# A change to a kernel

A Trainium2 kernel in raw Bass. Each change is traced through the code before it is run; then its result is given, and at the end why.

## The inputs

From the reference program:

~~~python
D_MODEL = 1024
BATCH = 1
SEQ = 512
DEPTH = 2
N_A_LAYERS = DEPTH // 2
N_B_LAYERS = DEPTH - N_A_LAYERS
GDN_HEADS = 8
GDN_DK = 128
GDN_DV = 128
D_QK = GDN_HEADS * GDN_DK
D_VA = GDN_HEADS * GDN_DV
GDN_CONV_CH = 2 * D_QK + D_VA
GDN_IN = 2 * D_QK + 2 * D_VA + 2 * GDN_HEADS
CONV_WIDTH = 4
CHUNK = 64
MLA_HEADS = 8
Q_LORA = 512
KV_LORA = 256
D_NOPE = 128
D_ROPE = 64
D_V = 128
ROPE_THETA = 10000.0
Q_BLOCK = 128
N_EXPERTS = 64
TOP_K = 8
N_GROUPS = 8
TOPK_GROUPS = 4
D_EXPERT = 256
D_SHARED = 256
ROUTED_SCALE = 2.5
EXPERT_BLOCK = 128
DN_ALPHA = (2 * DEPTH) ** 0.25
DN_BETA = (8 * DEPTH) ** -0.25
EPS = 1e-6
LN_EPS = 1e-5
F32 = jnp.float32
kernel_name = 'yoco_gdn_mla_moe_deepnorm'
~~~

The reference program's inputs, by name, type and shape:

~~~text
x: float32 [1, 512, 1024]
a_w_in: float32 [1, 1024, 4112]
a_conv_w: float32 [1, 4, 3072]
a_A_log: float32 [1, 8]
a_dt_bias: float32 [1, 8]
a_onorm_w: float32 [1, 128]
a_w_out: float32 [1, 1024, 1024]
b_w_dq: float32 [1, 1024, 512]
b_qnorm_w: float32 [1, 512]
b_w_uq: float32 [1, 512, 1536]
b_w_o: float32 [1, 1024, 1024]
kv_w_dkv: float32 [1024, 320]
kv_norm_w: float32 [256]
kv_w_ukv: float32 [256, 2048]
ln1_g: float32 [2, 1024]
ln1_b: float32 [2, 1024]
ln2_g: float32 [2, 1024]
ln2_b: float32 [2, 1024]
moe_w_router: float32 [2, 1024, 64]
moe_router_bias: float32 [2, 64]
moe_w_gate: float32 [2, 64, 1024, 256]
moe_w_up: float32 [2, 64, 1024, 256]
moe_w_down: float32 [2, 64, 256, 1024]
moe_ws_gate: float32 [2, 1024, 256]
moe_ws_up: float32 [2, 1024, 256]
moe_ws_down: float32 [2, 256, 1024]
~~~

## The kernel

This version passes the check below. Parts that the changes do not touch are left out, as marked.

~~~python
from contextlib import ExitStack
import numpy as np
import concourse.bass as bass
from concourse import mybir
F32 = mybir.dt.float32
F32R = mybir.dt.float32r
U32 = mybir.dt.uint32
I32 = mybir.dt.int32
ALU = mybir.AluOpType
ACT = mybir.ActivationFunctionType
AX = mybir.AxisListType
P = 128
T = 512
TT = T // P
D = 1024
KD = D // P
H = 8
HG = 4
CHUNK = 64
CONV = 4
N_QKV = 3 * H
Q_LORA = 512
KQ = Q_LORA // P
KV_LORA = 256
KC = KV_LORA // P
D_ROPE = 64
RH = D_ROPE // 2
QH = P + D_ROPE
E = 64
GROUPS = 8
PER = E // GROUPS
TOP_GROUPS = 4
FE = 256
RING = 6
SLOTS_IN_RING = 12
EXPERT_SLOTS = ((0, 1, 2), (6, 7, 8), (3, 4, 5), (9, 10, 11))
UNIT = 2048
# ... lines 38 to 78 left out
        self.sem, self.base = sem, 0
def build(nc, a, out):
    ctx = ExitStack()
    with ctx:
        def sb(name, shape, dt=F32, scope=ctx):
            return scope.enter_context(nc.sbuf_tensor(name, shape, dt))
        def sem(name):
            return Count(ctx.enter_context(nc.semaphore(name)))
        def sb_both(name, shape, scope=ctx):
            with nc.sbuf_tensor(name + "_r", shape, F32R) as as_f32r:
                pass
            return sb(name, shape, scope=scope), as_f32r
        bank = [ctx.enter_context(nc.psum_tensor(f"bank{i}", [P, 512], F32)) for i in range(8)]
# ... lines 92 to 95 left out
        ring, ring_r = sb_both("ring", [P, SLOTS_IN_RING, UNIT])
# ... lines 97 to 104 left out
        def heads(ap):
            return ap.rearrange("p (h q) -> p h q", q=P)
        def after(c, n):
            later = Count(c.sem)
            later.base = c.base + n
            return later
# ... lines 111 to 121 left out
        qkv_w_hi = sem("qkv_w_hi")
        qkv_w_lo = sem("qkv_w_lo")
# ... lines 124 to 134 left out
        ukv_ready = sem("ukv_ready")
        uq_ready = sem("uq_ready")
# ... lines 137 to 195 left out
        UNIT_UKV = len(units)
        for j in range(2):
            add_unit(rows_kp(a["kv_w_ukv"], 1024 * j, 1024), 1024, ukv_ready, 8 * (j + 1), next_slot())
        UNIT_UQ = len(units)
# ... lines 200 to 202 left out
        def slot_of(n):
            return place[n][0]
# ... lines 205 to 209 left out
        def loaded(n):
            slot, turn_no, _ = place[n]
            done = sum(1 for m in in_slot[slot][:turn_no] if not isinstance(m, tuple))
            return slot_loaded[slot].sem, LOADED * (done + 1)
        def unit_cols(n):
            width = units[n][1]
            k = units[n][0].shape[1]
            return ring[:, slot_of(n), 0:k * width].rearrange("p (k c) -> p k c", c=width)
# ... lines 218 to 236 left out
        def unit_wait(eng, n):
            eng.wait_ge(*loaded(n))
# ... lines 239 to 350 left out
        z_used = sem("z_used")
# ... lines 352 to 369 left out
        def z_cols(n):
            half, k = divmod(n, KD)
            slot = slot_of(12 + 2 * half)
# ... lines 373 to 397 left out
        def dve_z_lo(v, n):
            v.wait_ge(qkv_w_hi.sem, qkv_w_hi.base + 2 * N_QKV + n + 1)
            high, low = z_parts(n)
            nc.vector.tensor_tensor(two_halves(low), z_cols(n), two_halves(high).bitcast(F32), ALU.subtract).then_inc(qkv_w_lo.sem, 1)
        with nc.Block(name="gdn_projections") as block:
# ... lines 403 to 410 left out
            def _(act):
# ... lines 412 to 415 left out
                for n in range(2 * TT):
                    tt, half = divmod(n, 2)
                    act.wait_ge(tr_ready.sem, tr_ready.base + n + 1)
                    k, tok = slice(4 * half, 4 * half + 4), slice(tt * P, (tt + 1) * P)
# ... lines 420 to 466 left out
            def _(pe):
# ... lines 468 to 509 left out
                for n in range(2 * KD):
                    half, k = divmod(n, KD)
                    pe.wait_ge(qkv_w_lo.sem, qkv_w_lo.base + 2 * N_QKV + n + 1)
                    for tt in range(TT):
                        if k == 0 and half == 0 and tt == TT - 1:
                            pe.wait_ge(conv_done.sem, conv_done.base + N_QKV - 2)
                        elif k == 0 and half == 1:
                            if tt < 2:
                                pe.wait_ge(conv_done.sem, conv_done.base + N_QKV - 1 + tt)
                            elif tt == TT - 1:
                                pe.wait_ge(z_done.sem, z_done.base + 1)
                        out, tok = z_bank(half, tt)[:, :], slice(tt * P, (tt + 1) * P)
                        wh, wl = z_parts(n)
# ... lines 523 to 527 left out
                        elif tt == TT - 1:
                            last.then_inc(z_used.sem, 1)
# ... lines 530 to 538 left out
            def _(v):
                for n in range(2 * TT):
                    tt, half = divmod(n, 2)
                    v.wait_ge(hT_hi.sem, hT_hi.base + n + 1)
                    k, tok = slice(4 * half, 4 * half + 4), slice(tt * P, (tt + 1) * P)
                    nc.vector.tensor_tensor(hT_l[:, k, tok], heads(bank[n % 2][:, :]), hT_h[:, k, tok].bitcast(F32), ALU.subtract).then_inc(tr_copied.sem, 1)
# ... lines 545 to 563 left out
                def norms():
                    v.wait_ge(sums_ready.sem, sums_ready.base + 2 * H + 1)
                    nc.vector.tensor_scalar(sum_cols[:, :, :], heads(bank[6][:, :])[:, :, 0:2 * H], 1.0, EPS, ALU.mult, ALU.add).then_inc(sums_copied.sem, 1)
# ... lines 567 to 606 left out
        core = ExitStack()
# ... lines 608 to 613 left out
        attnT, S = ([pair(f"{n}{b}_") for b in range(2)] for n in ("attnT", "S"))
# ... lines 615 to 622 left out
        (cols_ready, cols_exp, cols_copied, rows_ready, arg_done, sym_done, upper_done, kq_ready, kq_done, b_ready, w_scaled, diag_done,
         xy_done, mask_done, prod_ready, prod_copied, y_ready, y_copied, xy_ready, ktok_ready, k_scaled, v_scaled, q_decayed,
         uw_ready, uw_copied, ws_ready, vnew_done, scan_ready, state_decayed, state_done, o_copied) = core_sems.values()
# ... lines 626 to 635 left out
        def dve_gate(v, tt):
            o = v_tok[:, tt, :, :]
            v.wait_ge(gate_open.sem, gate_open.base + tt + 1)
            nc.vector.tensor_tensor(o, o, heads(z_gate[:, tt, :]), ALU.mult).then_inc(gated_ready.sem, 1)
# ... lines 640 to 661 left out
        with nc.Block(name="gdn_delta_rule") as block:
# ... lines 663 to 681 left out
            def _(pe):
# ... lines 683 to 693 left out
                def gate_rows(s):
                    tt, g, tok, b = tile(s)
# ... lines 696 to 698 left out
                def keys_queries(s, half):
                    tt, g, tok, b = tile(s)
# ... lines 701 to 710 left out
                def gain_rows(s):
                    tt, g, tok, b = tile(s)
# ... lines 713 to 718 left out
                def keys_T(s):
                    tt, g, tok, b = tile(s)
# ... lines 721 to 723 left out
                def product(s, level):
                    tt, g, tok, b = tile(s)
# ... lines 726 to 732 left out
                def transpose_X(s, level):
                    tt, g, tok, b = tile(s)
# ... lines 735 to 737 left out
                def inverse(s, level):
                    tt, g, tok, b = tile(s)
# ... lines 740 to 750 left out
                def values_keys(s):
                    tt, g, tok, b = tile(s)
# ... lines 753 to 759 left out
                def from_state(s, c):
                    tt, g, tok, b = tile(s)
# ... lines 762 to 778 left out
                def from_values(s, c):
                    tt, g, tok, b = tile(s)
# ... lines 781 to 818 left out
            def _(act):
                def decay(s):
                    tt, g, tok, b = tile(s)
# ... lines 822 to 835 left out
                for kind, (rows, b) in enumerate(((row_parts, bank[2]), (row_parts2, bank[6]))):
                    act.wait_ge(row_made.sem, row_made.base + kind + 1)
                    nc.scalar.copy(rows, heads(b[0:H, :])).then_inc(row_copied.sem, 1)
                for s in both(0):
                    decay(s)
                for tt in range(TT):
                    for level in range(LV):
                        for s in both(tt):
                            _, g, _, b = tile(s)
                            act.wait_ge(prod_ready.sem, prod_ready.base + lev(s, level, LV) + 1)
                            nc.scalar.copy(prod_vnew[g][:, :, :], heads(b[1][:, :])).then_inc(prod_copied.sem, 1)
                            if level > 0:
                                act.wait_ge(y_ready.sem, y_ready.base + lev(s, level - 1, LV - 1) + 1)
                                nc.scalar.copy(Y[g][:, :, :], heads(b[2][:, :])).then_inc(y_copied.sem, 1)
# ... lines 850 to 857 left out
                    for s in both(tt):
# ... lines 859 to 861 left out
                        nc.scalar.copy(v_tok[:, tt, HG * g:HG * g + HG, :], heads(b[1][:, :])).then_inc(uw_copied.sem, 1)
                    for c in range(2):
# ... lines 864 to 866 left out
                        for s in both(tt):
                            _, g, _, b = tile(s)
                            act.wait_ge(scan_ready.sem, scan_ready.base + ev(s, c) + 1)
                            nc.scalar.copy(v_tok[R, tt, HG * g:HG * g + HG, :], heads(b[3][R, :])).then_inc(o_copied.sem, 1)
            @block.vector
            def _(v):
                def decay_arg(s):
                    tt, g, tok, b = tile(s)
# ... lines 875 to 878 left out
                    nc.vector.tensor_tensor(sym[g], upper[g] if tt > 0 else heads(b[0][:, :]), per_head(gcol[:, tt, HG * g:HG * g + HG]), ALU.subtract).then_inc(arg_done.sem, 1)
                def decayed(s, half):
                    tt, g, tok, b = tile(s)
# ... lines 882 to 888 left out
                def weighted(s):
                    tt, g, tok, b = tile(s)
# ... lines 891 to 896 left out
                    nc.vector.tensor_tensor(sym[g], sym[g], per_head(k_gain[:, tt, HG * g:HG * g + HG]), ALU.mult).then_inc(w_scaled.sem, 1)
                def first_X(s):
                    tt, g, tok, b = tile(s)
# ... lines 900 to 905 left out
                def first_Y(s):
                    tt, g, tok, b = tile(s)
                    link(v, "dve", nc.vector.tensor_tensor(Y[g][:, :, :], sym[g], planes(C_MT), ALU.mult))
                    nc.vector.tensor_tensor(Y[g][:, :, :], diag[g], Y[g][:, :, :], ALU.subtract).then_inc(xy_done.sem, 1)
                def scale_keys(s):
                    tt, g, tok, b = tile(s)
# ... lines 912 to 915 left out
                    nc.vector.tensor_tensor(keg_wT[g][:, :, :], heads(b[0][:, :]), per_head(ecol[:, 0, tt, hs]), ALU.mult).then_inc(k_scaled.sem, 1)
# ... lines 917 to 936 left out
                for tt in range(TT):
                    for level in range(LV):
                        for s in both(tt):
                            _, g, _, b = tile(s)
                            v.wait_ge(xy_ready.sem, xy_ready.base + lev(s, level, LV) + 1)
                            if level < LV - 1:
                                nc.vector.tensor_tensor(X[g][:, :, :], X[g][:, :, :], heads(b[3][:, :]), ALU.subtract).then_inc(xy_done.sem, 1)
                            else:
                                nc.vector.tensor_tensor(Y[g][:, :, :], Y[g][:, :, :], heads(b[2][:, :]), ALU.subtract).then_inc(xy_done.sem, 1)
# ... lines 946 to 967 left out
                    for c in range(2):
                        R = slice(c * CHUNK, (c + 1) * CHUNK)
                        for s in both(tt):
                            _, g, _, b = tile(s)
                            v.wait_ge(ws_ready.sem, ws_ready.base + ev(s, c) + 1)
                            nc.vector.tensor_tensor(prod_vnew[g][R, :, :], v_tok[R, tt, HG * g:HG * g + HG, :], heads(b[0][R, :]), ALU.subtract).then_inc(vnew_done.sem, 1)
                        if tt + 1 < TT:
                            first_X(2 * tt + 2 + c)
                        for s in both(tt) if (tt, c) != (TT - 1, 1) else ():
# ... lines 977 to 979 left out
                            nc.vector.tensor_tensor(state[g][:, :, :], sdec[g], heads(b[1][:, :]), ALU.add).then_inc(state_done.sem, 1)
# ... lines 981 to 986 left out
            def _(pool):
                def mask(s, level):
                    tt, g, tok, b = tile(s)
# ... lines 990 to 996 left out
                def diagonal(s):
                    tt, g, tok, b = tile(s)
                    if tt > 0:
                        pool.wait_ge(w_scaled.sem, w_scaled.base + s + 1)
                    nc.gpsimd.tensor_tensor(diag[g], planes(C_ID), per_head(k_gain[:, tt, HG * g:HG * g + HG]), ALU.mult).then_inc(diag_done.sem, 1)
                def upper_part(s):
                    tt, g, tok, b = tile(s)
# ... lines 1004 to 1007 left out
                def scale_values(s):
                    tt, g, tok, b = tile(s)
                    hs = slice(HG * g, HG * g + HG)
                    nc.gpsimd.tensor_tensor(v_tok[:, tt, hs, :], v_tok[:, tt, hs, :], per_head(k_norm[:, tt, hs]), ALU.mult).then_inc(v_scaled.sem, 1)
                def decay_queries(s):
                    tt, g, tok, b = tile(s)
                    hs = slice(HG * g, HG * g + HG)
                    nc.gpsimd.tensor_tensor(qkT[:, hs, tok], qkT[:, hs, tok], eg_row[g][:, :, :], ALU.mult).then_inc(q_decayed.sem, 1)
# ... lines 1016 to 1025 left out
                for tt in range(TT):
# ... lines 1027 to 1042 left out
                    for c in range(2):
                        for s in both(tt) if (tt, c) != (TT - 1, 1) else ():
# ... lines 1045 to 1047 left out
                            nc.gpsimd.tensor_tensor(sdec[g], state[g][:, :, :], eg_last[:, tt % 2, g, :, c:c + 1].to_broadcast([P, HG, P]), ALU.mult).then_inc(state_decayed.sem, 1)
# ... lines 1049 to 1063 left out
        def mixer_out(name, layer, mix_h, mix_l, w_hi):
# ... lines 1065 to 1070 left out
            def w_cols(n):
                half, k = divmod(n, KD)
                slot = slot_of(u0 + 2 * half)
                return ring[:, slot:slot + 2, k * 256:(k + 1) * 256]
            def w_low(n):
                half, k = divmod(n, KD)
                slot = slot_of(u0 + 2 * half)
# ... lines 1078 to 1081 left out
            def act_w_hi(act, first, last):
                for n in range(first, last):
                    half, k = divmod(n, KD)
                    if k == 0:
                        unit_wait(act, u0 + 2 * half)
                        unit_wait(act, u0 + 2 * half + 1)
                    nc.scalar.copy(w_high(n).rearrange("p (u c) -> p u c", u=2), w_cols(n)).then_inc(w_hi_done.sem, 1)
            def w_lo(v, n):
                v.wait_ge(w_hi_done.sem, w_hi_done.base + n + 1)
                nc.vector.tensor_tensor(w_low(n), w_cols(n), w_high(n).rearrange("p (u c) -> p u c", u=2).bitcast(F32), ALU.subtract).then_inc(w_lo_done.sem, 1)
            with nc.Block(name=name) as block:
# ... lines 1093 to 1099 left out
                def _(pe):
                    if gated:
                        pe_gated(pe, 0)
                    for n in range(2 * TT):
# ... lines 1104 to 1108 left out
                        out, tok = bank[4 + n % 2][:, :], slice(tt * P, (tt + 1) * P)
                        for k in range(KD):
# ... lines 1111 to 1113 left out
                            wh, wl = w_high(m), w_low(m)
# ... lines 1115 to 1184 left out
        small_in.base = SMALL_0
# ... lines 1186 to 1191 left out
        w_hi_done = sem("w_hi_done")
        w_lo_done = sem("w_lo_done")
# ... lines 1194 to 1207 left out
        def act_gated_hi(act, tt):
            if tt == 0:
                act.wait_ge(onorm_in.sem, onorm_in.base + 16)
            for half in range(2):
                n = 2 * tt + half
                act.wait_ge(tr_ready.sem, tr_ready.base + n + 1)
                nc.scalar.activation(gated_h[:, half * 4:half * 4 + 4, tt * P:(tt + 1) * P], heads(bank[n % 2][:, :]), ACT.Copy, scale=onorm[:, 0:1]).then_inc(gated_hi.sem, 1)
        def dve_gated_lo(v, tt):
            for half in range(2):
                n = 2 * tt + half
                v.wait_ge(gated_hi.sem, gated_hi.base + n + 1)
                k, tok = slice(half * 4, half * 4 + 4), slice(tt * P, (tt + 1) * P)
                nc.vector.scalar_tensor_tensor(out=gated_l[:, k, tok], in0=heads(bank[n % 2][:, :]), scalar=onorm[:, 0:1], in1=gated_h[:, k, tok].bitcast(F32), op0=ALU.mult, op1=ALU.subtract).then_inc(tr_copied.sem, 1)
# ... lines 1221 to 1226 left out
        def moe(layer):
# ... lines 1228 to 1313 left out
            def pe_gate_up(pe, r, i, shared=False, halfway=lambda: None):
# ... lines 1315 to 1325 left out
                for k in range(KD):
# ... lines 1327 to 1331 left out
                    else:
# ... lines 1333 to 1335 left out
                        wh, wl = gu_h[:, c, :, part * FE:(part + 1) * FE], gu_l[:, c, :, part * FE:(part + 1) * FE]
                        nc.tensor.matmul(out, lhsT=xl, rhs=wh, start=k == 0, stop=False)
                        nc.tensor.matmul(out, lhsT=xh, rhs=wl, start=False, stop=False)
                        last = nc.tensor.matmul(out, lhsT=xh, rhs=wh, start=False, stop=k == KD - 1)
# ... lines 1340 to 1351 left out
            def pe_down(pe, r, i, shared=False):
# ... lines 1353 to 1361 left out
                elif m in (3, TT):
                    pe.wait_ge(sum_done.sem, sum_done.base + m)
                elif m > TT:
                    pe.wait_ge(y_done.sem, y_done.base + r + 4 * i)
                xh, xl, xf = hmT_h[:, m % 2, :], hmT_l[:, m % 2, :], hmT_f[:, m % 2, :]
                for half in range(2):
                    out, c = down_bank(m, half)[:, :], slice(half * 512, half * 512 + 512)
# ... lines 1369 to 1371 left out
                    last = nc.tensor.matmul(out, lhsT=xf, rhs=ring[:, down_slot, CH + half * 512:CH + half * 512 + 512], start=False, stop=True)
# ... lines 1373 to 1382 left out
            def act_rows_T(act, r, i):
                for half in range(2):
# ... lines 1385 to 1387 left out
                    nc.scalar.copy(xgT_h[:, r % 2, 4 * half:4 * half + 4, :], heads(bank[2 + half][:, :])).then_inc(xgT_hi.sem, 1)
            def act_gu_hi(act, r, i, parts):
                gate_slot, _, arrived = item_units(r, i, False)
                for c in parts:
# ... lines 1392 to 1395 left out
                    nc.scalar.copy(gu_h[:, c, :, :], gate_up_cols(gate_slot, c * CH // 2, CH // 2)).then_inc(gu_hi.sem, 1)
            def act_down_hi(act, r, i, shared=False):
# ... lines 1398 to 1401 left out
                nc.scalar.copy(down_h[:, :], ring[:, down_slot, 0:CH]).then_inc(down_hi.sem, 1)
# ... lines 1403 to 1408 left out
            def act_hm_T(act, r, i, shared=False):
# ... lines 1410 to 1413 left out
                nc.scalar.copy(hmT_h[:, m % 2, :], bank[4][:, 0:P])
                nc.scalar.copy(hmT_f[:, m % 2, :], bank[4][:, P:2 * P]).then_inc(hmT_hi.sem, 1)
# ... lines 1416 to 1465 left out
            def dve_index(v, done):
                nc.vector.tensor_scalar(index_all[:, :], bank[5][:, T // 2:T // 2 + E], -1.0, float(T), ALU.mult, ALU.add).then_inc(done.sem, 1)
# ... lines 1468 to 1474 left out
            def dve_rows_T(v, r, i):
                for half in range(2):
                    v.wait_ge(xgT_hi.sem, xgT_hi.base + 2 * r + 1 + half + 8 * i)
                    k = slice(4 * half, 4 * half + 4)
                    nc.vector.tensor_tensor(xgT_l[:, r % 2, k, :], heads(bank[2 + half][:, :]), xgT_h[:, r % 2, k, :].bitcast(F32), ALU.subtract).then_inc(xgT_copied.sem, 1)
            def dve_hm_T(v, r, i, shared=False):
                m = r if shared else TT + r
                v.wait_ge(hmT_hi.sem, hmT_hi.base + m + 1 + 4 * i)
                nc.vector.tensor_tensor(hmT_l[:, m % 2, :], bank[4][:, 0:P], hmT_h[:, m % 2, :].bitcast(F32), ALU.subtract).then_inc(hmT_copied.sem, 1)
            def dve_gu_lo(v, r, i, parts):
                gate_slot, _, _ = item_units(r, i, False)
                for c in parts:
                    v.wait_ge(gu_hi.sem, gu_hi.base + CH_GU * r + c + 1 + 4 * CH_GU * i)
                    nc.vector.tensor_tensor(gu_l[:, c, :, :], gate_up_cols(gate_slot, c * CH // 2, CH // 2), gu_h[:, c, :, :].bitcast(F32), ALU.subtract).then_inc(gu_lo.sem, 1)
            def dve_down_lo(v, r, i, shared=False):
# ... lines 1490 to 1492 left out
                nc.vector.tensor_tensor(down_l[:, :], ring[:, down_slot, 0:CH], down_h[:, :].bitcast(F32), ALU.subtract).then_inc(down_lo.sem, 1)
            def dve_sum(v, tt):
# ... lines 1495 to 1497 left out
                for half in range(2):
                    c = slice(half * 512, half * 512 + 512)
# ... lines 1500 to 1520 left out
            def dve_route(v, while_tokens_turn):
# ... lines 1522 to 1542 left out
                low = const[:, C_LOW, 0:GROUPS * GROUPS].unsqueeze(1).to_broadcast([P, TT, GROUPS * GROUPS])
# ... lines 1544 to 1546 left out
                L(tt_(flat_ties, flat_ties, low, ALU.mult))
# ... lines 1548 to 1551 left out
                L(nc.vector.tensor_scalar(group_score[:, :, :], group_tmp[:, :, :], 1.0, -NEG, ALU.subtract, ALU.mult))
# ... lines 1553 to 1590 left out
            def pool_gather(pool, r, i):
# ... lines 1592 to 1598 left out
                def move(n):
                    pool.indirect_dma_start(out=middle_rows(xg[r % 2], n), out_offset=None, in_=h_rows, in_offset=bass.IndirectOffsetOnAxis(ap=list_idx[0:n, r % 4:r % 4 + 1], axis=0),
                                                   bounds_check=T - 1, oob_is_err=False).then_inc(gathered[r % 2].sem, 16)
                pool_rows(pool, r, i, move)
            def pool_scatter(pool, r, i):
# ... lines 1604 to 1615 left out
                def move(n):
                    pool.indirect_dma_start(out=moe_sum, out_offset=bass.IndirectOffsetOnAxis(ap=out_idx[0:n, r % 2:r % 2 + 1], axis=0), in_=middle_rows(y[r % 2], n), in_offset=None,
                                                   bounds_check=T - 1, oob_is_err=False, compute_op=ALU.add).then_inc(scattered.sem, 16)
# ... lines 1619 to 1640 left out
            else:
                ov = {"own": after(sel_done, 1), "lists": after(lists_done, 1), "slots": after(slots_ready, 1), "index": after(index_done, 1), "column": after(list_copied, E), "gathered": after(gathered0, 8 * E),
                      "slot_w": after(slot_w_done, E), "rowsT": after(xgT_ready, 2 * E), "rowsT_copied": after(xgT_copied, 2 * E), "gate_up": after(gu_ready, CH_GU * (TT + E)), "silu": after(silu2_done, TT + E),
                      "product": after(hm_done, TT + E), "hmT": after(hmT_ready, TT + E), "hmT_copied": after(hmT_copied, TT + E), "down": after(down_ready, TT + E), "result": after(y_done, E), "added": after(scattered, 16 * E)}
            ov["free"], ov["weights"] = sem(f"over_free{layer}"), sem(f"over_weights{layer}")
            def over_passes(eng, before_pass, expert, after_pass=lambda p: None):
                most_tokens = eng.value_load(most_int[0:1, 0:1])
                for p in range(1, T // CAP):
# ... lines 1649 to 1654 left out
            def sp_over(sp):
                weights = [a[w][layer].rearrange("e (p k) c -> e p (k c)", p=P) for w in ("moe_w_gate", "moe_w_up", "moe_w_down")]
                def expert(n, e):
                    sp.wait_ge(ov["free"].sem, ov["free"].base + n + 1 + e)
                    for j, slot in enumerate(OVER_SLOTS):
                        sp.dma_start(ring[:, slot, :], weights[j][bass.ds(e, 1), :, :].rearrange("e p c -> (e p) c")).then_inc(ov["weights"].sem, 16)
# ... lines 1661 to 1680 left out
            def pe_over(pe):
                def expert(n, e):
# ... lines 1683 to 1688 left out
                    for k in range(KD):
                        last = nc.tensor.matmul(bank[0][:, :], lhsT=hT[:, k, 0:P], rhs=ring[:, OVER_SLOTS[0]:OVER_SLOTS[0] + 2, k * FE:(k + 1) * FE], start=k == 0, stop=k == KD - 1)
# ... lines 1691 to 1696 left out
                    for half in range(2):
                        for j in range(2):
                            c = j * D + half * 512
                            last = nc.tensor.matmul(bank[6 + half][:, :], lhsT=hT[:, j, P:2 * P], rhs=ring[:, OVER_SLOTS[2], c:c + 512], start=j == 0, stop=j == 1)
                    last.then_inc(ov["down"].sem, 1)
                over_passes(pe, lambda p: pe_slots(pe, lambda pe: pe.wait_ge(ov["lists"].sem, ov["lists"].base + p), ov["slots"]), expert)
            def act_over(act):
                def expert(n, e):
                    act.wait_ge(ov["rowsT"].sem, ov["rowsT"].base + n + 1 + e)
                    nc.scalar.copy(hT[:, 0:4, 0:P], heads(bank[2][:, :]))
                    nc.scalar.copy(hT[:, 4:8, 0:P], heads(bank[3][:, :])).then_inc(ov["rowsT_copied"].sem, 1)
# ... lines 1708 to 1710 left out
                    nc.scalar.copy(hT[:, 0:2, P:2 * P], heads(bank[4][:, 0:2 * P])).then_inc(ov["hmT_copied"].sem, 1)
# ... lines 1712 to 1716 left out
            def pool_over(pool):
                pool.sem_inc(ov["free"].sem, 1)
                def expert(n, e):
# ... lines 1720 to 1722 left out
                    pool.indirect_dma_start(out=xg[0][:, :], out_offset=None, in_=h_rows, in_offset=bass.IndirectOffsetOnAxis(ap=list_idx[:, 0:1], axis=0),
                                                   bounds_check=T - 1, oob_is_err=False).then_inc(ov["gathered"].sem, 16)
                    pool.wait_ge(ov["result"].sem, ov["result"].base + n + 1 + e)
                    bump(pool)
                    pool.indirect_dma_start(out=moe_sum, out_offset=bass.IndirectOffsetOnAxis(ap=list_idx[:, 0:1], axis=0), in_=y[0][:, :], in_offset=None,
                                                   bounds_check=T - 1, oob_is_err=False, compute_op=ALU.add).then_inc(ov["added"].sem, 16)
# ... lines 1729 to 1764 left out
            with nc.Block(name=f"moe{layer}") as block:
                @block.sync
                def _(sp):
# ... lines 1768 to 1773 left out
                    def load_unit(r, i, j):
# ... lines 1775 to 1778 left out
                        for h in range(2):
                            w, c0 = (weights[h], j * HALF) if j < 2 else (weights[2], h * HALF)
                            sp.dma_start(ring[:, slot_of(n), h * HALF:(h + 1) * HALF], w[bass.ds(r + 4 * i, 1), :, c0:c0 + HALF].rearrange("e p c -> (e p) c")).then_inc(slot_loaded[slot_of(n)].sem, 16)
# ... lines 1782 to 1875 left out
                def _(v):
# ... lines 1877 to 1879 left out
                    own(nc.vector.tensor_copy(remaining[:, 0, :], bank[5][:, 0:T // 2]))
# ... lines 1881 to 1965 left out
        kT, kT_r = sb_both("kT", [P, H, T], scope=att)
        k_ropeT = sb("k_ropeT", [P, T], scope=att)
        v_all = ring[:, 6:8, :].rearrange("p a (b d) -> p (a b) d", d=D)
        qT, qT_r = sb_both("qT", [P, H, T], scope=att)
        q_ropeT = sb("q_ropeT", [P, H // 2, T], scope=att)
        mla = ExitStack()
        q_norm_w = sb("q_norm_w", [P, Q_LORA], scope=mla)
        ckv = sb("ckv", [P, TT, KV_LORA + D_ROPE], scope=mla)
        k_rope2 = sb("k_rope2", [P, TT, 2, D_ROPE], scope=mla)
# ... lines 1975 to 1982 stand in the diff
        cq_copied = sem("cq_copied")
        ms_done = sem("ms_done")
        root_done = sem("root_done")
        kv_normed = sem("kv_normed")
        q_normed = sem("q_normed")
        low_ready = sem("low_ready")
        low_copied = sem("low_copied")
        ukv_copied = sem("ukv_copied")
        uq_copied = sem("uq_copied")
# ... lines 1992 to 1997 stand in the diff
                pe.wait_ge(rotT_copied.sem, rotT_copied.base + j - 1)
            for tt in range(TT):
                last = nc.tensor.transpose(bank[6 + j % 2][:, tt * P:(tt + 1) * P], rot[:, tt, :, :].rearrange("p a d -> p (a d)"), ident)
            last.then_inc(rotT_ready.sem, 1)
        def copy_rotated(act, j):
            act.wait_ge(rotT_ready.sem, rotT_ready.base + j + 1)
            nc.scalar.copy(q_ropeT[:, j, :], bank[6 + j % 2][:, :]).then_inc(rotT_copied.sem, 1)
        with nc.Block(name="mla_projections") as block:
# ... lines 2006 to 2011 left out
            def _(pe):
                for j in range(2):
                    unit_wait(pe, UNIT_DKV + j)
                w_dkv = ring[:, slot_of(UNIT_DKV):slot_of(UNIT_DKV) + 2, 0:KD * DKV].rearrange("p j (k c) -> p k j c", c=DKV)
# ... lines 2016 to 2021 left out
                for n in range(2 * TT):
                    u, tt = divmod(n, TT)
                    if tt == 0:
                        unit_wait(pe, UNIT_DQ + u)
# ... lines 2026 to 2029 left out
                    w = unit_cols(UNIT_DQ + u)
# ... lines 2031 to 2033 left out
                for tt in range(TT):
                    pe.wait_ge(kv_normed.sem, kv_normed.base + tt + 1)
                    if tt >= 2:
                        pe.wait_ge(low_copied.sem, low_copied.base + tt - 1)
                    for j in range(KC):
                        nc.tensor.transpose(bank[tt % 2][:, j * P:(j + 1) * P], ckv[:, tt, j * P:(j + 1) * P], ident)
# ... lines 2040 to 2060 stand in the diff
                    pe.wait_ge(low_copied.sem, low_copied.base + TT + tt - 1)
                    for j in range(KQ):
                        last = nc.tensor.transpose(bank[tt % 2][:, j * P:(j + 1) * P], cq[:, tt, j * P:(j + 1) * P], ident)
                    last.then_inc(low_ready.sem, 1)
                pe.wait_ge(low_copied.sem, low_copied.base + 2 * TT)
                for j in range(4):
                    unit_wait(pe, UNIT_UQ + j)
                    w = unit_cols(UNIT_UQ + j)
                    for m in range(3):
                        n = 3 * j + m
                        if n < 2:
                            pe.wait_ge(ukv_copied.sem, ukv_copied.base + 15 + n)
                        else:
# ... lines 2074 to 2081 stand in the diff
                                    turn = w[:, k, :].rearrange("p (h c) -> p h c", c=QH)[:, :, P:QH]
                                    last = nc.tensor.matmul(b[:, tt * P:(tt + 1) * P], lhsT=cqT[:, k, tt * P:(tt + 1) * P], rhs=turn, start=k == 0, stop=k == KQ - 1)
                        last.then_inc(uq_ready.sem, 1)
                    if j >= 1:
                        rotated_T(pe, j - 1)
                rotated_T(pe, 3)
            @block.scalar
            def _(act):
                for tt in range(TT):
                    act.wait_ge(ckv_ready.sem, ckv_ready.base + tt + 1)
                    nc.scalar.copy(ckv[:, tt, :], bank[4 + tt % 2][:, 0:KV_LORA + D_ROPE]).then_inc(ckv_copied.sem, 1)
                for n in range(2 * TT):
                    u, tt = divmod(n, TT)
                    act.wait_ge(cq_ready.sem, cq_ready.base + n + 1)
                    nc.scalar.copy(cq[:, tt, u * 256:(u + 1) * 256], bank[4 + n % 2][:, 0:256]).then_inc(cq_copied.sem, 1)
                    if n == 2:
                        act.wait_ge(ms_done.sem, ms_done.base + TT)
# ... lines 2099 to 2116 stand in the diff
                        if j >= 1 or m >= 1:
                            act.wait_ge(uq_copied.sem, uq_copied.base + 3 * j + m)
# ... lines 2119 to 2127 stand in the diff
                    tt_(tmp1, x2, sin, ALU.mult)
                    tt_(out2, x2, cos, ALU.mult)
                    ins = tt_(tmp2, x1, sin, ALU.mult)
                    done(ins)
                    tt_(out1, out1, tmp1, ALU.subtract)
                    return tt_(out2, out2, tmp2, ALU.add)
# ... lines 2134 to 2145 left out
                link(v, "dve", nc.vector.reciprocal(low_ms[:, 0, :], low_ms[:, 0, :]))
                for tt in range(TT):
                    c = ckv[:, tt, 0:KV_LORA]
                    nc.vector.scalar_tensor_tensor(out=c, in0=c, scalar=low_ms[:, 0, tt:tt + 1], in1=kv_norm_w[:, :], op0=ALU.mult, op1=ALU.mult).then_inc(kv_normed.sem, 1)
                for tt in range(TT):
                    v.wait_ge(cq_copied.sem, cq_copied.base + TT + tt + 1)
# ... lines 2152 to 2162 stand in the diff
                    v.wait_ge(uq_copied.sem, uq_copied.base + n)
                    if j >= 1:
                        v.wait_ge(rotT_ready.sem, rotT_ready.base + j)
                    b = bank[4 + n % 2][:, :].rearrange("p (t a d) -> p t a d", t=TT, a=2)
                    for side in range(2):
                        def count(ins, side=side):
                            if side:
                                ins.then_inc(uq_copied.sem, 1)
                                v.wait_ge(uq_copied.sem, uq_copied.base + n + 1)
                            else:
                                link(v, "dve", ins)
# ... lines 2174 to 2179 stand in the diff
        peak = sb("peak", [P, 3], scope=att)
        total = sb("total", [P, 3], scope=att)
        attended_h = sb("attended_h", [P, H, T], F32R, scope=att)
        attended_l = sb("attended_l", [P, H, T], F32R, scope=att)
        rows_ready.base += 2
# ... lines 2185 to 2199 left out
        with nc.Block(name="mla_attention") as block:
# ... lines 2201 to 2207 left out
            def _(pe):
# ... lines 2209 to 2224 left out
                for n in range(NA + 3):
                    if n < NA:
# ... lines 2227 to 2229 left out
                        width, q = (qt + 1) * P, slice(qt * P, (qt + 1) * P)
                        half = slice(64 * (h % 2), 64 * (h % 2) + 64)
                        nc.tensor.matmul(s_bank[n % 3][:, 0:width], lhsT=qT[:, h, q], rhs=kT[:, h, 0:width], start=True, stop=False)
                        nc.tensor.matmul(s_bank[n % 3][:, 0:width], lhsT=q_ropeT[half, h // 2, q], rhs=k_ropeT[half, 0:width], start=False, stop=True).then_inc(s_ready.sem, 1)
# ... lines 2234 to 2238 left out
            def _(v):
                def copy_out_lo(n):
                    qt, h = divmod(n, H)
                    q = slice(qt * P, (qt + 1) * P)
                    v.wait_ge(pv_hi.sem, pv_hi.base + n + 1)
                    nc.vector.tensor_tensor(attended_l[:, h, q], bank[4 + n % 2][:, 0:P], attended_h[:, h, q].bitcast(F32), ALU.subtract).then_inc(pv_copied.sem, 1)
# ... lines 2245 to 2266 left out
            def _(act):
                def copy_probs(n):
# ... lines 2269 to 2272 left out
                    nc.scalar.copy(probsT[:, n % 2, 0:qt + 1, :], heads(bank[2 + n % 2][:, 0:(qt + 1) * P])).then_inc(pT_copied.sem, 1)
                def copy_out(n):
                    qt, h = divmod(n, H)
                    act.wait_ge(pv_ready.sem, pv_ready.base + n + 1)
                    nc.scalar.copy(attended_h[:, h, qt * P:(qt + 1) * P], bank[4 + n % 2][:, 0:P]).then_inc(pv_hi.sem, 1)
# ... lines 2278 to 2294 left out
def kernel(**inputs):
# ... lines 2296 to 2302 left out
    out = nc.dram_tensor("out", (1, T, D), F32, kind="ExternalOutput").ap()
# ... lines 2304 to 2306 left out
~~~

## The check

Each version is built for the chip and then run in the instruction-level simulator with its race detector on. The run must end, and the outputs must be finite and agree with the reference within bounds. A version can fail by a data race, a semaphore race, a deadlock, NaN or inf, wrong values, a read of memory that it has not written, or a refusal by the build. The simulator fills memory that was never written with NaN and refuses most reads of bytes that still belong to an earlier tile. The race detector takes semaphore waits and drains, with what follows from them, as order. Queue order serves between TensorE's matmuls and transposes, except in the row-tile case below; on another engine it does not order a compute instruction's write after an earlier compute instruction's read, whatever the distance. It also counts as data races, when nothing orders them, two engines on one PSUM bank and 32-partition quadrant, reads included; two matmuls from different row tiles of one tiling mode into one bank and quadrant; and two Pool instructions in which different Q7 cores both read or both write the same 16 partitions, the cores being counted from each operand's start partition. A wait on an engine's compute instruction covers its earlier compute instructions. Most reads of SBUF or PSUM bytes last written under another tensor's name are refused, padding included.

## Change 1, to the kernel above

~~~diff
--- before.py
+++ after.py
@@ -1975,8 +1975,12 @@
         cq = sb("cq", [P, TT, Q_LORA], scope=mla)
         low_sq = sb("low_sq", [P, Q_LORA], scope=mla)
         low_ms = sb("low_ms", [P, 2, TT], scope=mla)
-        cT = sb("cT", [P, KC, T], scope=mla)
+        cT_h = sb("cT_h", [P, KC, T], F32R, scope=mla)
         cqT = sb("cqT", [P, KQ, T], scope=mla)
+        cqT_h = sb("cqT_h", [P, KQ, T], F32R, scope=mla)
+        cqT_l = sb("cqT_l", [P, KQ, T], F32R, scope=mla)
+        with nc.sbuf_tensor("cT_l", [P, KC, T], F32R) as cT_l:
+            pass
         rot = sb("rot", [P, TT, 2, D_ROPE], scope=mla)
         rot_tmp = sb("rot_tmp", [P, TT, 2, D_ROPE], scope=mla)
         ckv_copied = sem("ckv_copied")
@@ -1992,6 +1996,39 @@
         rotated = sem("rotated")
         rotT_ready = sem("rotT_ready")
         rotT_copied = sem("rotT_copied")
+        low_hi, up_hi, up_lo = (after(c, n) for c, n in ((z_used, 2 * (KD - 1)), (qkv_w_hi, 2 * N_QKV + 2 * KD), (w_hi_done, 0)))
+        def ukv_parts(j):
+            slot = slot_of(UNIT_UKV + j)
+            return [r[:, i, :].rearrange("p (k c) -> p k c", k=KC) for r, i in ((ring, slot), (ring_r, 8 + j), (ring_r, slot))]
+        def uq_parts(j):
+            slot = slot_of(UNIT_UQ + j)
+            raw, low = (r[:, slot, 0:KQ * 2 * QH].rearrange("p (k m c) -> p k m c", k=KQ, m=2)[:, :, :, 0:P] for r in (ring, ring_r))
+            return raw, ring_r[:, 8 + j % 2, 0:KQ * 2 * P].rearrange("p (k m c) -> p k m c", k=KQ, m=2), low
+        def act_ukv_hi(act, j, half):
+            if half == 0:
+                unit_wait(act, UNIT_UKV + j)
+            raw, high, _ = ukv_parts(j)
+            c = slice(512 * half, 512 * half + 512)
+            nc.scalar.copy(high[:, :, c], raw[:, :, c]).then_inc(up_hi.sem, 1)
+        def dve_ukv_lo(v, j, half):
+            v.wait_ge(up_hi.sem, up_hi.base + 2 * j + half + 1)
+            raw, high, low = ukv_parts(j)
+            c = slice(512 * half, 512 * half + 512)
+            nc.vector.tensor_tensor(low[:, :, c], raw[:, :, c], high[:, :, c].bitcast(F32), ALU.subtract).then_inc(up_lo.sem, 1)
+        def act_uq_hi(act, j):
+            unit_wait(act, UNIT_UQ + j)
+            if j < 2:
+                act.wait_ge(ukv_ready.sem, ukv_ready.base + 8 * (j + 1))
+            else:
+                act.wait_ge(uq_ready.sem, uq_ready.base + 3 * (j - 1))
+            raw, high, _ = uq_parts(j)
+            for m in range(2):
+                nc.scalar.copy(high[:, :, m, :], raw[:, :, m, :]).then_inc(up_hi.sem, 1)
+        def dve_uq_lo(v, j):
+            raw, high, low = uq_parts(j)
+            for m in range(2):
+                v.wait_ge(up_hi.sem, up_hi.base + 4 + 2 * j + m + 1)
+                nc.vector.tensor_tensor(low[:, :, m, :], raw[:, :, m, :], high[:, :, m, :].bitcast(F32), ALU.subtract).then_inc(up_lo.sem, 1)
         def rotated_T(pe, j):
             pe.wait_ge(rotated.sem, rotated.base + j + 1)
             if j >= 2:
@@ -2040,21 +2077,26 @@
                     nc.tensor.transpose(bank[tt % 2][:, KC * P:(KC + 1) * P], k_rope2[:, tt, :, :].rearrange("p a d -> p (a d)"), ident).then_inc(low_ready.sem, 1)
                 pe.wait_ge(low_copied.sem, low_copied.base + TT)
                 for j in range(2):
-                    unit_wait(pe, UNIT_UKV + j)
-                    w = unit_cols(UNIT_UKV + j)
+                    _, wh, wl = ukv_parts(j)
                     for m in range(8):
                         n = 8 * j + m
+                        if m in (0, 2):
+                            pe.wait_ge(up_lo.sem, up_lo.base + 2 * j + m // 2 + 1)
                         if n < 2:
                             pe.wait_ge(cq_copied.sem, cq_copied.base + 2 * TT - 1 + n)
                         else:
                             pe.wait_ge(ukv_copied.sem, ukv_copied.base + n - 1)
+                        out = bank[4 + n % 2][:, :]
                         for k in range(KC):
                             if m < HG:
-                                last = nc.tensor.matmul(bank[4 + n % 2][:, :], lhsT=w[:, k, m * 256:m * 256 + P], rhs=cT[:, k, :], start=k == 0, stop=k == KC - 1)
+                                w_h, w_l = wh[:, k, m * 256:m * 256 + P], wl[:, k, m * 256:m * 256 + P]
+                                pairs = ((w_l, cT_h[:, k, :]), (w_h, cT_l[:, k, :]), (w_h, cT_h[:, k, :]))
                             else:
-                                tt = m - HG
-                                values = w[:, k, :].rearrange("p (h c) -> p h c", c=256)[:, :, P:256]
-                                last = nc.tensor.matmul(bank[4 + n % 2][:, :], lhsT=cT[:, k, tt * P:(tt + 1) * P], rhs=values, start=k == 0, stop=k == KC - 1)
+                                tok = slice((m - HG) * P, (m - HG + 1) * P)
+                                v_h, v_l = (w[:, k, :].rearrange("p (h c) -> p h c", c=256)[:, :, P:256] for w in (wh, wl))
+                                pairs = ((cT_l[:, k, tok], v_h), (cT_h[:, k, tok], v_l), (cT_h[:, k, tok], v_h))
+                            for i, (lhsT, rhs) in enumerate(pairs):
+                                last = nc.tensor.matmul(out, lhsT=lhsT, rhs=rhs, start=k == 0 and i == 0, stop=k == KC - 1 and i == 2)
                         last.then_inc(ukv_ready.sem, 1)
                 for tt in range(TT):
                     pe.wait_ge(q_normed.sem, q_normed.base + tt + 1)
@@ -2074,8 +2116,12 @@
                             pe.wait_ge(uq_copied.sem, uq_copied.base + n - 1)
                         b = bank[4 + n % 2]
                         if m < 2:
+                            pe.wait_ge(up_lo.sem, up_lo.base + 4 + 2 * j + m + 1)
+                            _, wh, wl = uq_parts(j)
                             for k in range(KQ):
-                                last = nc.tensor.matmul(b[:, :], lhsT=w[:, k, m * QH:m * QH + P], rhs=cqT[:, k, :], start=k == 0, stop=k == KQ - 1)
+                                nc.tensor.matmul(b[:, :], lhsT=wl[:, k, m, :], rhs=cqT_h[:, k, :], start=k == 0, stop=False)
+                                nc.tensor.matmul(b[:, :], lhsT=wh[:, k, m, :], rhs=cqT_l[:, k, :], start=False, stop=False)
+                                last = nc.tensor.matmul(b[:, :], lhsT=wh[:, k, m, :], rhs=cqT_h[:, k, :], start=False, stop=k == KQ - 1)
                         else:
                             for tt in range(TT):
                                 for k in range(KQ):
@@ -2099,18 +2145,26 @@
                         nc.scalar.activation(low_ms[:, 0, :], low_ms[:, 0, :], ACT.Sqrt, bias=eps_col[:, 0:1], scale=1.0 / KV_LORA).then_inc(root_done.sem, 1)
                 act.wait_ge(ms_done.sem, ms_done.base + 2 * TT)
                 nc.scalar.activation(low_ms[:, 1, :], low_ms[:, 1, :], ACT.Sqrt, bias=eps_col[:, 0:1], scale=1.0 / Q_LORA).then_inc(root_done.sem, 1)
+                act_ukv_hi(act, 0, 0)
                 for tt in range(TT):
                     act.wait_ge(low_ready.sem, low_ready.base + tt + 1)
-                    nc.scalar.copy(cT[:, :, tt * P:(tt + 1) * P], heads(bank[tt % 2][:, 0:KC * P]))
-                    nc.scalar.copy(k_ropeT[:, tt * P:(tt + 1) * P], bank[tt % 2][:, KC * P:(KC + 1) * P]).then_inc(low_copied.sem, 1)
+                    nc.scalar.copy(k_ropeT[:, tt * P:(tt + 1) * P], bank[tt % 2][:, KC * P:(KC + 1) * P])
+                    nc.scalar.copy(cT_h[:, :, tt * P:(tt + 1) * P], heads(bank[tt % 2][:, 0:KC * P])).then_inc(low_hi.sem, 1)
+                act_ukv_hi(act, 0, 1)
                 for n in range(16):
                     j, m = divmod(n, 8)
                     act.wait_ge(ukv_ready.sem, ukv_ready.base + n + 1)
                     dst = kT[:, HG * j + m, :] if m < HG else v_all[:, m - HG, j * 512:(j + 1) * 512]
                     nc.scalar.copy(dst, bank[4 + n % 2][:, :]).then_inc(ukv_copied.sem, 1)
+                    if n in (1, 3):
+                        act_ukv_hi(act, 1, n // 2)
+                    elif n == 9:
+                        act_uq_hi(act, 0)
                 for tt in range(TT):
                     act.wait_ge(low_ready.sem, low_ready.base + TT + tt + 1)
-                    nc.scalar.copy(cqT[:, :, tt * P:(tt + 1) * P], heads(bank[tt % 2][:, :])).then_inc(low_copied.sem, 1)
+                    nc.scalar.copy(cqT[:, :, tt * P:(tt + 1) * P], heads(bank[tt % 2][:, :]))
+                    nc.scalar.copy(cqT_h[:, :, tt * P:(tt + 1) * P], heads(bank[tt % 2][:, :])).then_inc(low_hi.sem, 1)
+                act_uq_hi(act, 1)
                 for j in range(4):
                     for m in range(2):
                         act.wait_ge(uq_ready.sem, uq_ready.base + 3 * j + m + 1)
@@ -2119,9 +2173,15 @@
                         nc.scalar.copy(qT[:, 2 * j + m, :], bank[4 + (3 * j + m) % 2][:, :]).then_inc(uq_copied.sem, 1)
                     if j >= 1:
                         copy_rotated(act, j - 1)
+                    if j + 2 < 4:
+                        act_uq_hi(act, j + 2)
                 copy_rotated(act, 3)
             @block.vector
             def _(v):
+                def low_part(low, high, blocks, tt, n):
+                    v.wait_ge(low_hi.sem, low_hi.base + n + 1)
+                    tok = slice(tt * P, (tt + 1) * P)
+                    nc.vector.tensor_tensor(low[:, :, tok], heads(bank[tt % 2][:, 0:blocks * P]), high[:, :, tok].bitcast(F32), ALU.subtract).then_inc(low_copied.sem, 1)
                 def rotate(out1, out2, x1, x2, cos, sin, tmp1, tmp2, done):
                     tt_ = nc.vector.tensor_tensor
                     tt_(out1, x1, cos, ALU.mult)
@@ -2152,11 +2212,21 @@
                     link(v, "dve", nc.vector.tensor_tensor(low_sq[:, :], cq[:, tt, :], cq[:, tt, :], ALU.mult))
                     nc.vector.tensor_reduce(low_ms[:, 1, tt:tt + 1], low_sq[:, :], AX.X, ALU.add).then_inc(ms_done.sem, 1)
                     v.wait_ge(ms_done.sem, ms_done.base + TT + tt + 1)
+                dve_ukv_lo(v, 0, 0)
+                for tt in range(TT):
+                    low_part(cT_l, cT_h, KC, tt, tt)
+                dve_ukv_lo(v, 0, 1)
                 v.wait_ge(root_done.sem, root_done.base + 2)
                 link(v, "dve", nc.vector.reciprocal(low_ms[:, 1, :], low_ms[:, 1, :]))
                 for tt in range(TT):
                     c = cq[:, tt, :]
                     nc.vector.scalar_tensor_tensor(out=c, in0=c, scalar=low_ms[:, 1, tt:tt + 1], in1=q_norm_w[:, :], op0=ALU.mult, op1=ALU.mult).then_inc(q_normed.sem, 1)
+                dve_ukv_lo(v, 1, 0)
+                dve_ukv_lo(v, 1, 1)
+                dve_uq_lo(v, 0)
+                for tt in range(TT):
+                    low_part(cqT_l, cqT_h, KQ, tt, TT + tt)
+                dve_uq_lo(v, 1)
                 for j in range(4):
                     n = 3 * j + 2
                     v.wait_ge(uq_ready.sem, uq_ready.base + n + 1)
@@ -2174,6 +2244,8 @@
                         last = rotate(rot[:, :, side, 0:RH], rot[:, :, side, RH:], b[:, :, side, 0:RH], b[:, :, side, RH:], cos, sin,
                                       rot_tmp[:, :, side, 0:RH], rot_tmp[:, :, side, RH:], count)
                     last.then_inc(rotated.sem, 1)
+                    if j + 2 < 4:
+                        dve_uq_lo(v, j + 2)
         mla.close()
         probs = sb("probs", [P, 3, T], scope=att)
         probsT = sb("probsT", [P, 2, TT, P], scope=att)
~~~

### Trace

1. The diff, hunk by hunk.
   - Allocation: `cT` becomes `cT_h` (F32R, 4 KiB per partition). `cqT_h` and `cqT_l` are added at 8 KiB each. `cT_l` is opened and closed, so `rot` and `rot_tmp` may share its bytes.
   - Helpers: `low_hi`, `up_hi`, `up_lo` ride on `z_used`, `qkv_w_hi`, `w_hi_done`. High weight parts go to ring slots 8 and 9, low parts over the raw weights.
   - PE: three-term products in banks 4 and 5, with waits on `up_lo`; the `unit_wait` for UKV is removed.
   - ACT: high copies, increments of `low_hi` and `up_hi`.
   - DVE: low parts, increments of `low_copied` and `up_lo`.

2. Does the aliased `cT_l` clash? It takes 2 × 512 × 4 = 4096 bytes. `rot` and `rot_tmp` take 4 × 2 × 64 × 4 = 2048 bytes each, so together they cover it. Any earlier DVE use is followed by `v.wait_ge(ms_done.sem, ms_done.base + TT + tt + 1)`, a wait on DVE's own later instruction, before `low_part` writes. PE reads `cT_l` in the UKV products. DVE next writes `rot` after `uq_ready` at 3, a PE increment issued after those products. The alias is ordered both ways, and all of `cT_l` is written in four 128-column pieces before PE passes `low_copied` at TT.

3. Banks 0 and 1. ACT copies k_rope and then `cT_h`, whose increment is `low_hi` 1 for tt=0. DVE waits 1, reads bank 0, increments `low_copied` to 1. PE reuses bank 0 at tt=2 after `low_copied` 1. Meanwhile ACT is on bank 1. For tt=3, PE waits 2. In the query part DVE waits 5 to 8, after ACT has made both copies of the bank. No two engines meet on a bank. `low_copied` still reaches 4 and then 8, now from DVE alone.

4. UKV weights, by count. `up_hi` is incremented at (0,0), (0,1), then (1,0) after n=1 and (1,1) after n=3, giving 1 to 4. DVE waits `2 * j + half + 1`, the same numbers, and raises `up_lo` to 1 to 4. PE waits `2 * j + m // 2 + 1` at m=0 and m=2: 1, 2, 3, 4. Heads m=0,1 use columns 0 to 511, and m=2,3 use 512 to 1023. The value products come after both halves. The removed PE `unit_wait` is replaced by ACT's wait, carried through `up_hi` and `up_lo`. DVE overwrites the raw half only after ACT's copy of that half is complete.

5. UQ weights. ACT makes j=0 after n=9, giving `up_hi` 5 and 6, and DVE waits 5 and 6. Slot 8 is rewritten after `ukv_ready` 8, when PE has left unit 0. j=1 uses slot 9 after 16. j=2 waits `uq_ready` 3, j=3 waits 6. PE waits `up_lo` 5 to 12. The low part covers only the first 128 columns of each 192, so the rope columns that PE reads as `turn` remain DMA data under `ring`. Slot assignments of UKV and UQ are left out.

6. Is there a cycle? ACT's j=1 copies wait for DVE's `uq_copied` 3, and DVE's rotation j=0 waits `uq_ready` 3. DVE has already made the lows for units 0 and 1. PE therefore finishes unit 1 and `rotated_T(0)`. `copy_rotated(0)` then passes, ACT makes high part 3, and DVE makes low part 3 after rotation 1. High part 2 follows ACT's j=0 copies and precedes that chain. Every wait has a source that does not depend on it.

7. Operands. Both matmul inputs are F32R, written by ACT copies and DVE subtracts into F32R tensors. Outputs are 512 fp32, one bank. Start is set once per group, at k=0 and the first term, and this matches the Trainium skill on PSUM, where `first_mm` begins a group and the rest accumulate. Space grows by 16 KiB while the total cannot be formed, since many allocations are left out.

8. The borrowed semaphores. `qkv_w_hi` ends at 2 × 24 + 16 = 64 by `dve_z_lo`, and `after` adds 64. `z_used` is raised in the `elif tt == TT - 1` branch. Fourteen increments fit if the last k of each half increments `z_ready` instead, but that branch head is left out. Neither name shows a later use.

9. `w_hi_done` is different. `up_lo` is a separate `Count` with the base of that moment plus 0, and DVE increments its semaphore 4 + 8 = 12 times. `mixer_out` increments the same name 2 × KD = 16 times (`nc.scalar.copy(w_high(n)...).then_inc(w_hi_done.sem, 1)`) and waits `w_hi_done.base + n + 1` in `w_lo`. An offset of 0 fits only if the base was moved past the first mixer's 16. Otherwise PE's `up_lo` waits would be met at once. Who uses it afterwards? `mixer_out` takes `layer`, `mix_h`, `mix_l`; `attended_h` and `attended_l` are made for such a call after attention.

10. Following that call with numbers: the semaphore is at 16 + 12 = 28 and the base at 16, since the diff adds 12 to no base. `w_lo(v, 0)` waits 17 and passes at once; n up to 11 also passes before ACT has copied any block. DVE then reads `w_high(n)` with nothing ordering it after ACT's write, and writes the low part likewise. The lines that move the base and any rebinding inside `mixer_out` are left out, so this rests on the printed name.

11. Weighing. The projection block itself closes in steps 2 to 6. The open fault is the 12 uncounted increments on `w_hi_done`, met in the second output projection as an unordered DVE read against an ACT write. A stale read or a semaphore complaint ranks behind it. If that call used another semaphore, the riskiest access would be the aliased `cT_l`, closed by the `ms_done` and `uq_ready` waits. The forecast is a data race, held with moderate confidence.

Verdict before the run: it fails with a data race (chance of passing: 42 in 100).

### Result

The version failed with a data race.

~~~text
RaceCondition: Single-core race (core 0)
READ(ring) without proper synchronization with prior op WRITE(ring) that updates slot_loaded4 to 688, but this READ only waited on slot_loaded4 >= 672. The prior op is SDMA packets on HWDGE queue of SP (qSPDynamicHW) engines 0,1,2,3,4,5,6,7,8,9,10,11,12,13,14,15 (#486 on engine 0).
Prior Instruction I-8175 :  SP DMACopy wait:S[ukv_ready]>=8 out=[dt.float32@ring_set+8192:[[24576, 128], [256, 4], [1, 256]]] in=[dt.float32@in_b_w_o_set:[[1024, 128], [131072, 4], [1, 256]]] queue=qSPDynamicHW mode=Copy oob_is_err=True cce_op=AluOpType.bypass single_packet=False ant_dge_precooked=True  update:S[slot_loaded4]+=16
Current Instruction I-10415 : DVE TensorTensor wait:S[w_hi_done]>=17 out=[dt.float32r@ring_r_set+8192:[[24576, 128], [2048, 2], [1, 256]]] in=[dt.float32@ring_set+8192:[[24576, 128], [2048, 2], [1, 256]], dt.float32@kT_r_set:[[4096, 128], [1, 512]]] op=AluOpType.subtract  update:S[w_lo_done]++1
~~~

## Trying a fix

Step 10 found it. I-10415 is `w_lo(v, 0)`: its `w_hi_done>=17` is already met by the 12 `up_lo` increments, so ACT's `unit_wait` is not carried over and only `slot_loaded4>=672` is known, not the DMA's 688. The base must advance by 12.

~~~diff
--- before.py
+++ after.py
@@ -2248,4 +2248,5 @@
                         dve_uq_lo(v, j + 2)
         mla.close()
+        w_hi_done.base += 12
         probs = sb("probs", [P, 3, T], scope=att)
         probsT = sb("probsT", [P, 2, TT, P], scope=att)
~~~

With the base at 28, `w_lo(v, 0)` waits for 29, which only ACT's first block of the second projection can supply. `up_lo` keeps its own base of 16, so the waits in the projection block stay as they were. No space or semaphore is added. The risk is a left-out line that sets the base absolutely, or a later user of `z_used` or `qkv_w_hi` whose count the change also shifts; no printed line shows either. Chance of passing: 85 in 100.

The patched version passed the check.

The pass confirms that counting the twelve increments in the base closes the reported race; the patched version was not run on a chip. It cures the fault and gives up no printed overlap or part of the change. The same habit remains on `z_used` and `qkv_w_hi`, which gain 8 and 12 increments with no base advanced. No printed line uses either later, and this run met no fault there.

## Why change 1 failed

The rule comes from the code and the check: a wait for a count orders its engine only if it cannot be met before the increments it stands for. Before the change the semaphore and its base agreed when the second projection began, so DVE's first wait needed ACT's first copy.

A chip would be harmed too (not run). DVE may read `w_high` before ACT writes it, and may overwrite raw weights that ACT still has to read. Separate engines synchronize only through semaphores, as the Trainium skill's architecture overview states.

The trace in hindsight. The forecast was right. Steps 9 and 10 decided it, and they hold. Step 10 named the `w_high` read against ACT's write. The checker reported the same instruction's other input, the raw `ring` data against its DMA; both lose their order through the one wait.

Step 10 rested on left-out lines for the base of 16 and for the semaphore used inside `mixer_out`; the message settles both. Step 8 left the `z_used` branch head open; the patched version keeps that borrowing and the `qkv_w_hi` one, so neither is a fault under this check. The `cT_l` alias also stands in the patched version.

To carry over. When a change reuses an existing semaphore under a new counter, count its added increments and look for every later wait on the same semaphore. If that wait's base does not include them and they can come before the increments it stands for, it can be met early, and every order that rests on it alone, DMA arrivals included, is lost.
